# A change to a kernel

A Trainium2 kernel in raw Bass. Each change is traced through the code before it is run; then its result is given, and at the end why.

## The inputs

From the reference program:

~~~python
D_MODEL = 1024
BATCH = 1
SEQ = 512
DEPTH = 2
CHUNK = 64
Q_BLOCK = 128
N_MIXERS = 3
EPS = 1e-6
RET_HEADS = 4
RET_DK = D_MODEL
RET_DV = 2 * D_MODEL
RET_HK = RET_DK // RET_HEADS
RET_HV = RET_DV // RET_HEADS
RET_IN = 2 * RET_DK + 2 * RET_DV
ROPE_BASE = 10000.0
FOX_HEADS = 16
FOX_HD = 64
FOX_W = FOX_HEADS * FOX_HD
FOX_IN = 4 * FOX_W + FOX_HEADS
FOX_FORGET_BIAS = 2.0
GLA_HEADS = 4
GLA_DK = D_MODEL // 2
GLA_DV = D_MODEL
GLA_HK = GLA_DK // GLA_HEADS
GLA_HV = GLA_DV // GLA_HEADS
GLA_RANK = 16
GLA_TAU = 16.0
GLA_IN = 2 * GLA_DK + 2 * GLA_DV + GLA_RANK
MAX_POS_OFFSET = 100000
DEPTH_2 = 1
SB_HEADS = 8
SB_HEAD_DIM = 128
SB_WIDTH = SB_HEADS * SB_HEAD_DIM
SB_BLOCK = 128
GDN_HEADS = 8
GDN_HEAD_DIM = 128
GDN_WIDTH = GDN_HEADS * GDN_HEAD_DIM
GDN_CONV = 4
GDN_CHUNK = 64
PEER_HEADS = 8
PEER_N_KEYS = 128
PEER_N_EXPERTS = PEER_N_KEYS * PEER_N_KEYS
PEER_D_KEY = 256
PEER_HALF = PEER_D_KEY // 2
PEER_TOPK = 16
PEER_TOKEN_BLOCK = 128
def setup_inputs(seed=0):
    out = dict(first_inputs(seed))
    for name, value in second_inputs(seed + 1).items():
        if name != "x":
            out[name + "_2"] = value
    return out
def setup_inputs(seed=0):
    import zlib
    import numpy as np
    out = dict(_drawn_inputs(seed))
    spreads = {}
    factors = {'norm_g': 3.372,
     'fox_b_f': 2.947,
     'fox_q_gain': 8.0,
     'fox_k_gain': 8.0,
     'final_g': 3.359,
     'mix_norm_w_2': 3.047,
     'sb_q_norm_w_2': 26.807,
     'sb_k_norm_w_2': 26.07,
     'gdn_out_norm_w_2': 17.558,
     'ffn_norm_w_2': 26.44}
    for name, (base, spread) in spreads.items():
        noise = np.random.default_rng([zlib.crc32(name.encode()), seed]).standard_normal(out[name].shape)
        drawn = base * np.exp(spread * noise) if base else spread * noise
        out[name] = __import__('jax').numpy.asarray(drawn.astype(out[name].dtype))
    for name, factor in factors.items():
        out[name] = (out[name] * factor).astype(out[name].dtype)
    return out
~~~

## The kernel

This version passes the check below. Parts that the changes do not touch are left out, as marked.

~~~python
import math
from contextlib import ExitStack, contextmanager
import numpy as np
import concourse.bass as bass
import concourse.mybir as mybir
F32 = mybir.dt.float32
F32R = mybir.dt.float32r
BF16 = mybir.dt.bfloat16
I32 = mybir.dt.int32
U32 = mybir.dt.uint32
ALU = mybir.AluOpType
ACT = mybir.ActivationFunctionType
AX = mybir.AxisListType.X
P = 128
S = 512
D = 1024
TT = S // P
KT = D // P
CW = 512
KH = KT // 2
EPS = 1e-6
RET_HEADS, RET_HK, RET_HV, RET_DV = 4, 256, 512, 2048
FOX_HEADS, FOX_HD = 16, 64
SB_HEADS, SB_HD = 8, 128
GDN_HEADS, GDN_HD, CONV = 8, 128, 4
# ... lines 26 to 31 stand in the diff
C_HALF = 256
C_LE = 384
C_LT = 512
C_GT = 640
C_DIAG = 768
C_INV = 896
C_IOTA = 897
C_SEL = 913
C_WIDTH = C_SEL + FOX_HEADS * P
def shape_constants():
    r = np.arange(P)
    c = np.zeros((P, C_WIDTH), np.float32)
    c[:, C_IDENT:C_IDENT + P] = np.eye(P)
    c[:, C_ONES:C_ONES + P] = 1.0
    c[:, C_HALF:C_HALF + P] = (r[:, None] // 64) == (r[None] // 64)
    c[:, C_LE:C_LE + P] = r[:, None] <= r[None]
    c[:, C_LT:C_LT + P] = r[:, None] < r[None]
    c[:, C_GT:C_GT + P] = r[:, None] > r[None]
    c[:, C_DIAG:C_DIAG + P] = np.where(r[None] <= r[:, None], 0.0, NEG)
    c[:, C_INV] = np.float32(10000.0) ** (-np.arange(P, dtype=np.float32) / np.float32(P))
    c[:, C_IOTA:C_IOTA + TOPK] = np.arange(TOPK)
# ... lines 53 to 75 left out
        self.engine, self.sem, self.n, self.base = engine, sem, 0, 0
# ... lines 77 to 89 left out
def build(nc, a, out):
# ... lines 91 to 101 left out
    def sbuf(stack, name, shape, dt=F32, side=None):
        return stack.enter_context(nc.sbuf_tensor(name, shape, dt, side=side))
    raw = [sbuf(ctx, f"weights_raw{h}", [P, KH, CW], side="right") for h in range(2)]
    split_tiles = ctx.enter_context(ExitStack())
    whi = [sbuf(split_tiles, f"weights_high{h}", [P, KH, CW], F32R, side="right") for h in range(2)]
    wlo = [sbuf(split_tiles, f"weights_low{h}", [P, KH, CW], F32R, side="right") for h in range(2)]
# ... lines 108 to 113 left out
    pb = ctx.enter_context(nc.psum_tensor("proj_banks", [P, 4, CW], F32))
# ... lines 115 to 134 left out
    def load(sp, src, c, g, join=True):
        for h in range(2):
            sp.wait_ge(w_split[h], g + 1)
            sp.dma_start(raw[h][:, :, :], src(c, h)).then_inc(w_loaded[h], 16)
            if join:
                join_rows(sp)
    def load_chunks(sp, src, n, then=None):
        g0 = state["g"]
        for c in range(1, n):
            load(sp, src, c, g0 + c)
# ... lines 145 to 160 left out
    def stream(engine, split, n, *segments, ends=False):
        done = 0
        for first, count, body, *linked in list(segments) + [(n, 0, None)]:
            for lo, number, work, link in ((done, first - done, None, ()), (first, count, body, linked)):
# ... lines 165 to 168 left out
                with (link[0].loop(number // 2, link[1]) if link else rounds(engine, number // 2 - peel)) as i:
                    for slot in range(2):
                        split_second(split, lo + slot, i)
                        split_next(split, lo + slot, i)
                        if work is not None:
                            work(i, slot)
                if peel:
                    for slot in range(2):
                        split_second(split, n - 2 + slot)
                        if slot == 0:
                            split_next(split, n - 2)
                        if work is not None:
                            work(number // 2 - 1, slot)
            done = first + count
    def per_tile(engine, first, read):
        g0 = state["g"] + first
        def body(i, slot):
            for t in range(4):
                engine.wait_ge(tile_full[t], i * 2 + (g0 + slot + 2))
                read(i, slot, t).then_inc(tile_free[t], 1)
# ... lines 189 to 195 left out
    def project(pe, first, n, feature_major, act, split_k=False, ready=None):
        g0 = state["g"] + first
        a_hi, a_lo = act
        with rounds(pe, n // 2) as i:
            for slot in range(2):
                opens, closes = not (split_k and slot == 1), not (split_k and slot == 0)
                for h in range(2):
                    pe.wait_ge(w_split[h], i * 2 + (g0 + slot + 2))
                    for t in range(4):
                        if h == 0 and opens:
                            pe.wait_ge(tile_free[t], i * 2 + (g0 + slot + 1))
                        ts = slice(t * P, (t + 1) * P)
                        for k in range(KH):
                            kk = h * KH + k + (KT if split_k and slot else 0)
# ... lines 210 to 218 left out
                            last.then_inc(first_used, 1)
    def project_half(pe, c, h, act, feature_major=True, tiles=range(4), ready=None):
        g = state["g"] + c
        a_hi, a_lo = act
        pe.wait_ge(w_split[h], g + 2)
        for t in tiles:
            if h == 0:
                pe.wait_ge(tile_free[t], g + 1)
            ts = slice(t * P, (t + 1) * P)
            for k in range(KH):
                kk = h * KH + k
                if ready is not None and t == 0:
                    pe.wait_ge(ready, kk + 1)
                w_cols, a_cols = (ts, slice(0, S)) if feature_major else (slice(0, CW), ts)
                last = passes(pb[:, t, :], whi[h][:, k, w_cols], wlo[h][:, k, w_cols], a_hi[:, kk, a_cols],
                              a_lo[:, kk, a_cols], feature_major, h == 0 and k == 0, h == 1 and k == KH - 1)
            if h == 1:
                last.then_inc(tile_full[t], 1)
            elif t == 3:
                last.then_inc(first_used, 1)
    def stage_end(n):
# ... lines 240 to 246 stand in the diff
            self.src, self.parts, self.n = src, parts, n
            self.hi_ready, self.ready = sem(tag + "in_high_ready"), sem(tag + "in_ready")
        def high(self, tiles):
            for k in tiles:
                nc.scalar.copy(self.parts[0][:, k, :], self.src[:, k, :]).then_inc(self.hi_ready, 1)
        def low(self, tiles):
            for k in tiles:
                nc.vector.wait_ge(self.hi_ready, k + 1)
                nc.vector.tensor_tensor(self.parts[1][:, k, :], self.src[:, k, :],
# ... lines 256 to 262 stand in the diff
                                                            sem(tag + "on_y_ready"), sem(tag + "on_squares"),
                                                            sem(tag + "on_y_squares"))
        e_ready, root_done, first_root_done, diag_ready = (sem(tag + "on_e_ready"), sem(tag + "on_root"),
                                                           sem(tag + "on_first_root"), sem(tag + "on_diag_ready"))
        ht_full, ht_read, low_ready = sem(tag + "on_ht_full"), sem(tag + "on_ht_read"), sem(tag + "on_low_ready")
        shift_full, shift_ready = sem(tag + "on_shift_full"), sem(tag + "on_shift_ready")
        z, gain, trash, gy, dg, ss = work
        tiles = 2 * KT if split_k else KT
# ... lines 271 to 277 stand in the diff
            def half_of(half):
                return slice(half * CW, (half + 1) * CW)
            with nc.Block() as block:
                @block.sync
                def _(sp):
                    if x_from is not None:
                        sp.dma_start(x[:, :, :], x_from).then_inc(x_loaded, 16)
                    load(sp, w_src, 1, g0 + 1)
                    sp.wait_ge(inp.ready, tiles)
                    sp.dma_start(gain[:, :], gain_row.partition_broadcast(P)).then_inc(g_loaded, 16)
                    if first is not None:
                        sp.dma_start(first[1][:, :], first[0].partition_broadcast(P)).then_inc(f_loaded, 16)
                    for c in range(2, n):
                        load(sp, w_src, c, g0 + c)
                    load(sp, then, 0, g0 + n)
                @block.tensor
                def _(pe):
                    def half_product(c, h, of):
                        opens, closes = not (split_k and c % 2), not (split_k and c % 2 == 0)
                        pe.wait_ge(w_split[h], g0 + c + 2)
                        for t in of:
                            if h == 0 and opens:
                                pe.wait_ge(tile_free[t], g0 + c + 1)
                            for k in range(KH):
                                kk = h * KH + k + (KT if split_k and c % 2 else 0)
                                if t == 0:
                                    pe.wait_ge(inp.ready, kk + 1)
                                cols = slice(t * P, (t + 1) * P)
                                last = passes(pb[:, t, :], whi[h][:, k, :], wlo[h][:, k, :], inp.parts[0][:, kk, cols],
                                              inp.parts[1][:, kk, cols], False, opens and h == 0 and k == 0,
# ... lines 308 to 324 left out
                    if modulated:
                        for f in range(KT):
                            last = nc.tensor.matmul(pa[:, 0, f:f + 1], gate[0:1, f * P:(f + 1) * P], ones[0:1, 0:1],
# ... lines 328 to 341 left out
                def _(act):
                    def square(t):
                        act.wait_ge(tile_free[t], stored(1))
                        act.wait_ge(inp.ready, tiles)
                        if t:
                            act.wait_ge(sq_done, t)
                            if first is not None:
# ... lines 349 to 351 left out
                        if first is None:
# ... lines 353 to 358 left out
                        nc.scalar.activation(trash[:, :], first[2][:, t, :], ACT.Square, accum_out=ss[:, 1, t:t + 1]
# ... lines 360 to 379 left out
                    inp.high(range(KH))
                    for c in range(n):
                        split_second(high, c)
                        if c == 0:
                            inp.high(range(KH, tiles))
# ... lines 385 to 395 left out
                def _(dve):
                    link = Steps(dve, step)
                    def store(c, t):
# ... lines 399 to 401 left out
                        if gate is None:
                            nc.vector.tensor_tensor(x[:, t, cols], pb[:, t, :], x[:, t, cols], ALU.add
                                                    ).then_inc(tile_free[t], per_half)
                            return
                        link(nc.vector.tensor_tensor(gy[:, t % 2, :], pb[:, t, :],
                                                     gate[:, 2 * D + half * CW:2 * D + (half + 1) * CW], ALU.mult))
                        nc.vector.tensor_tensor(x[:, t, cols], x[:, t, cols], gy[:, t % 2, :], ALU.add
                                                ).then_inc(tile_free[t], per_half)
                    def offset(t):
                        if first is not None:
                            dve.wait_ge(sq_done, t + 1)
                            nc.vector.tensor_scalar(ss[:, 2, t:t + 1], ss[:, 0, t:t + 1], EPS / D, EPS * EPS,
                                                    ALU.mult, ALU.add).then_inc(e_ready, 1)
                    def scales(t):
                        dve.wait_ge(root_done, t + 1)
                        root = ss[:, 5, t:t + 1] if first is not None else roots[:, t:t + 1]
                        link(nc.vector.reciprocal(root, ss[:, 3, t:t + 1]))
                        nc.vector.tensor_scalar_mul(dg[:, t, :], ident, root).then_inc(diag_ready, 1)
                        if first is not None:
                            dve.wait_ge(first_root_done, t + 1)
                            link(nc.vector.reciprocal(roots[:, t:t + 1], ss[:, 4, t:t + 1]))
                    def keep_low(m):
                        dve.wait_ge(ht_read, m + 1)
                        if modulated:
                            for f in range(4):
                                k, cols = 4 * (m % 2) + f, slice(m // 2 * P, (m // 2 + 1) * P)
                                last = nc.vector.scalar_tensor_tensor(
                                    into[1][:, k, cols], pa[:, m % 4, f * P:(f + 1) * P], shift[:, k:k + 1],
                                    into[0][:, k, cols].bitcast(F32), ALU.add, ALU.subtract)
# ... lines 431 to 435 left out
                    inp.low(range(KH))
                    if x_from is not None:
                        dve.wait_ge(x_loaded, 16)
                    for c in range(n):
                        split_second(low, c)
                        if c == 0:
                            inp.low(range(KH, tiles))
                        split_next(low, c)
                        if c == 0:
                            dve.wait_ge(inp.ready, tiles)
                            dve.wait_ge(g_loaded, 16)
                            if modulated:
                                dve.wait_ge(shift_full, 1)
                                nc.vector.tensor_copy(shift, pa[:, 0, 0:KT]).then_inc(shift_ready, 1)
                                nc.vector.scalar_tensor_tensor(gain[:, :], gate[:, D:2 * D], 1.0, gain[:, :],
                                                               ALU.add, ALU.mult).then_inc(gain_ready, 1)
                            elif first is not None:
                                dve.wait_ge(f_loaded, 16)
                                nc.vector.tensor_tensor(gain[:, :], gain[:, :], first[1][:, :], ALU.mult
# ... lines 455 to 476 left out
                def _(pool):
                    pool.wait_ge(inp.ready, tiles)
                    if modulated or first is not None:
# ... lines 480 to 482 left out
                    for half in range(2):
                        cols = half_of(half)
                        for t in range(TT):
                            pool.wait_ge(tile_free[t], stored(half))
                            if first is not None:
                                nc.gpsimd.tensor_tensor(first[2][:, t, cols], x[:, t, cols], first[1][:, cols], ALU.mult
# ... lines 489 to 492 left out
    def retention(mod, gate_row, then, right):
# ... lines 494 to 501 left out
        with ExitStack() as st:
# ... lines 503 to 509 left out
            with ExitStack() as st2:
                parts = input_parts(st2, "h0_", KT)
# ... lines 512 to 523 left out
                scale_sum = mod[:, 2 * D:3 * D]
# ... lines 525 to 527 left out
                def sums(q):
                    if q < 2:
                        return gate_sum[:, q * CW:(q + 1) * CW]
                    return mod[:, (q - 2) * CW:(q - 1) * CW] if q < 6 else gate_sum[:, (q - 6) * CW:(q - 5) * CW]
# ... lines 532 to 553 left out
                with nc.Block() as block:
                    @block.sync
                    def _(sp):
# ... lines 557 to 586 left out
                        sp.dma_start(mod[0:1, 0:2 * D], a["mod_b"][1:2, 0:2 * D]).then_inc(bias_loaded, 16)
# ... lines 588 to 608 left out
                    def _(pool):
                        nc.gpsimd.memset(mod[:, 0:2 * D], 0.0).then_inc(cleared, 1)
# ... lines 611 to 615 left out
                    def _(pe):
# ... lines 617 to 657 left out
                        project_half(pe, 0, 0, parts, tiles=range(0, 2), ready=h_ready)
# ... lines 659 to 661 left out
                        project_half(pe, 0, 0, parts, tiles=range(2, 4))
# ... lines 663 to 673 left out
                    def _(dve):
                        link = Steps(dve, step)
                        def sum_scale(half):
                            c = 2 + half
                            for k in range(KT):
# ... lines 679 to 684 left out
                                last = nc.vector.scalar_tensor_tensor(out_cols, early[c][:, k, :], cols[:, k:k + 1],
                                                                      out_cols, ALU.mult, ALU.add)
                                last.then_inc(sum_ready, 1) if k == KT - 1 else link(last)
                        def affine_columns(half, of_shift, of_scale):
                            ks = slice(4 * half, 4 * half + 4)
                            dve.wait_ge(pc_full, 2 * half + 2)
                            nc.vector.tensor_tensor(shift[:, ks], of_shift, cols[:, KT + 4 * half:KT + 4 * half + 4],
                                                    ALU.add)
                            link(nc.vector.tensor_tensor(scale[:, ks], of_scale,
                                                         cols[:, 2 * KT + 4 * half:2 * KT + 4 * half + 4], ALU.add))
                            link(nc.vector.scalar_tensor_tensor(scale[:, ks], scale[:, ks], 1.0,
                                                                cols[:, 3 * KT + 4 * half:3 * KT + 4 * half + 4],
                                                                ALU.add, ALU.mult))
                        def modulate(k):
                            if k >= 2:
                                dve.wait_ge(h_ready, k - 1)
                            nc.vector.tensor_scalar(tmp[:, k % 2, :], xt[:, k, :], scale[:, k:k + 1], shift[:, k:k + 1],
                                                    ALU.mult, ALU.add).then_inc(tmp_ready, 1)
# ... lines 703 to 706 left out
                        def sum_unit(u):
# ... lines 708 to 717 left out
                            for k in range(KH):
                                last = nc.vector.scalar_tensor_tensor(
                                    sums(q), late[u % 4][:, k, :], cols[:, half * KH + k:half * KH + k + 1], sums(q),
                                    ALU.mult, ALU.add)
                                last.then_inc(unit_done, 1) if k == KH - 1 else link(last)
                        def rotate(c):
                            i, slot = c // 2, c % 2
                            for pair in range(2):
# ... lines 726 to 735 left out
                                to = 4 * (2 * slot + pair) + 2 * i
                                nc.vector.tensor_tensor(qk[:, to, :], t1[:, 0, :], t1[:, 1, :], ALU.subtract)
                                link(nc.vector.tensor_tensor(qk[:, to + 1, :], t1[:, 2, :], t1[:, 3, :], ALU.add))
# ... lines 739 to 748 left out
                        for part in (c1, c2, c3):
                            link(nc.vector.scalar_tensor_tensor(ang[:, :], turn[:, :], -part, ang[:, :],
                                                                ALU.mult, ALU.add))
# ... lines 752 to 758 left out
                        link(nc.vector.tensor_tensor(quarter[:, :], quarter[:, :], turn[:, :], ALU.add))
# ... lines 760 to 796 left out
                    def _(act):
# ... lines 798 to 800 left out
                        def keep(qs):
                            for q in qs:
                                b = (q if q < 2 else q - 2) % 4
                                act.wait_ge(mod_full, q + 1)
                                to = mod[:, 2 * D + q * CW:2 * D + (q + 1) * CW] if q < 2 else sums(q)
# ... lines 806 to 854 left out
            with ExitStack() as st2:
                dec = sbuf(st2, "decay", [P, 2, S])
                sc = sbuf(st2, "ret_st", [P, 2, TT, S])
                bn = sbuf(st2, "ret_bn", [P, 6])
                mv = sbuf(st2, "ret_mv", [P, RET_HEADS * TT, 4])
                nrm = sbuf(st2, "ret_nrm", [P, 2, CW])
# ... lines 861 to 966 left out
            parts = input_parts(right, "h1_", KT, "right")
            output_norm("ret_", ret_out_src, 4, qk, then, parts, work, a["norm_g"][1], gate=mod, modulated=True,
                        split_k=True, x_from=a["x"][0].rearrange("(t p) d -> p t d", p=P))
# ... lines 970 to 974 left out
    def head_norm(tag, tiles, n_tiles, sq_ones, count, columns_of, eps_of_sum=False):
        sq_ready, ss_full, root_ready, scaled, step = (sem(tag + "sq"), sem(tag + "ss"), sem(tag + "hroot"),
                                                       sem(tag + "hscaled"), sem(tag + "hstep"))
        with ExitStack() as st:
            sq = sbuf(st, tag + "hsq", [P, 4, S])
            rt = sbuf(st, tag + "hrt", [P, 8, S])
            with nc.Block() as block:
                @block.scalar
                def _(act):
                    for n0 in range(0, n_tiles, 4):
                        group = range(n0, n0 + 4)
                        for n in group:
                            if n >= 4:
                                act.wait_ge(ss_full, n - 3)
                            nc.scalar.activation(sq[:, n % 4, :], tiles[:, n, :], ACT.Square).then_inc(sq_ready, 1)
# ... lines 990 to 1008 left out
                def _(dve):
                    for n in range(n_tiles):
                        dve.wait_ge(root_ready, n + 1)
                        gain = columns_of(n)
                        nc.vector.scalar_tensor_tensor(tiles[:, n, :], tiles[:, n, :],
                                                       1.0 if gain is None else gain, rt[:, n % 8, :],
                                                       ALU.mult, ALU.mult).then_inc(scaled, 1)
    def forgetting(mod, gate_row, then, parts, right, right2):
# ... lines 1017 to 1020 left out
        with ExitStack() as st:
# ... lines 1022 to 1034 left out
            with ExitStack() as st2:
                sq = sbuf(st2, "fox_sq", [P, 4, S])
# ... lines 1037 to 1039 left out
                wf_r = sbuf(st2, "fox_wf_split", [P, 2, KT, ROWS], F32R)
# ... lines 1041 to 1056 left out
                with nc.Block() as block:
                    @block.sync
                    def _(sp):
                        sp.dma_start(mod[:, 2 * D:3 * D], gate_row[0].partition_broadcast(P)).then_inc(gate_loaded, 16)
# ... lines 1061 to 1148 left out
                    def _(dve):
# ... lines 1150 to 1171 left out
                        nc.vector.tensor_tensor(sel[:, :, :], cst[:, 0:H].unsqueeze(2).broadcast_to([P, H, P]),
                                                cst[:, 32:32 + H].unsqueeze(2).broadcast_to([P, H, P]), ALU.add)
# ... lines 1174 to 1185 left out
                        link(nc.vector.tensor_tensor_scan(ncum[:, :], zf[:, 3, :], zf[:, 0, :], 0.0, ALU.mult, ALU.add))
# ... lines 1187 to 1282 left out
            right.close()
# ... lines 1284 to 1287 left out
            with ExitStack() as st2:
                WIDTH = sum(S - j * P for j in range(TT))
                pt = sbuf(st2, "fox_pt", [P, 2, 2, WIDTH])
                inv = sbuf(st2, "fox_inv", [P, 2, S])
# ... lines 1292 to 1295 left out
                def weights(m, half, j):
                    first = sum(S - jj * P for jj in range(j))
                    return pt[:, m % 2, half, first:first + S - j * P]
# ... lines 1299 to 1363 left out
                            dve.wait_ge(o_full, m + 1)
                            nc.vector.tensor_tensor(sg[down, m, :], sg[down, m, :], pa[down, 3, :], ALU.mult
                                                    ).then_inc(down_read, 1)
                            dve.wait_ge(sums_ready, 2 * m + 1)
                            nc.vector.tensor_tensor(sg[up, m, :], sg[up, m, :], pa[up, 2, :], ALU.mult
                                                    ).then_inc(o_read, 1)
                            dve.wait_ge(sums_ready, 2 * m + 2)
                            nc.vector.reciprocal(inv[:, m % 2, :], inv[:, m % 2, :]).then_inc(inv_ready, 1)
                            dve.wait_ge(inv_ready, m + 1)
                            dve.wait_ge(down_read, m + 1)
                            dve.wait_ge(o_read, m + 1)
                            nc.vector.tensor_tensor(sg[:, m, :], sg[:, m, :], inv[:, m % 2, :], ALU.mult
                                                    ).then_inc(scaled_gate, 1)
            attention.close()
            osb = sbuf(right2[0], "o_sb", [P, SB_HEADS, S], side="right")
            parts = input_parts(right2[1], "h2_", KT, "right")
            z = sbuf(st, "nf_z", [P, TT, D])
            gain, first_gain = mod[:, 0:D], mod[:, D:2 * D]
            trash = sbuf(st, "nf_sq", [P, D])
            gy = sbuf(st, "fox_gy", [P, 2, CW])
            dg = sbuf(st, "nf_diag", [P, TT, P])
# ... lines 1385 to 1391 stand in the diff
        H = SB_HEADS
        q = osb
        final_normed = osb[:, :, :].rearrange("p (t b) n -> p t (b n)", b=2)
        x_scaled = sem("x_scaled")
        with ExitStack() as st:
            k_ = sbuf(st, "sb_k", [P, H, S])
            v = sbuf(st, "sb_v", [P, TT, D])
            gains = sbuf(st, "sb_gains", [P, 3])
            gq_loaded, gk_loaded, g_ready = sem("sb_gq_loaded"), sem("sb_gk_loaded"), sem("sb_gains_ready")
            sq_ready, ss_full, ln_done, root_ready, scaled = (sem("sb_sq_ready"), sem("sb_ss"), sem("sb_ln"),
                                                              sem("sb_root"), sem("sb_scaled"))
            g0 = state["g"]
            with ExitStack() as st2:
                sq = sbuf(st2, "sb_sq", [P, 8, S])
                rt = sbuf(st2, "sb_rt", [P, 8, S])
                def head(i):
                    return q[:, i, :] if i < H else k_[:, i - H, :]
                with nc.Block() as block:
                    @block.sync
                    def _(sp):
                        sp.dma_start(gains[:, 0:1], a["sb_q_norm_w_2"][0].rearrange("(p o) -> p o", o=1)
# ... lines 1413 to 1504 left out
            with ExitStack() as st2:
                B, RING, EXACT = 3, 4, 30.0
                ln1 = sbuf(st2, "sb_ln1", [P, 2, 10 * P])
                soft = sbuf(st2, "sb_soft", [P, 2, 10 * P])
                at_ = sbuf(st2, "sb_a", [P, 2, 10 * P])
                zc = sbuf(st2, "sb_z", [P, RING, 10 * P])
                from_here = sbuf(st2, "sb_from_here", [P, P])
                mask_r, ident_r = sbuf(st2, "sb_mask", [P, P], F32R), sbuf(st2, "sb_ident", [P, P], F32R)
# ... lines 1513 to 1519 left out
                def of_tile(tile_, h, j, first=0):
                    lo = first_of[bank_of[j]] + col_of[j]
                    return tile_[:, h % 2, lo + first * P:lo + S - j * P]
                def part(tile_, h, b, ring=2):
                    return tile_[:, h % ring, first_of[b]:first_of[b] + width[b]]
                with nc.Block() as block:
# ... lines 1526 to 1610 left out
                    def _(dve):
# ... lines 1612 to 1637 left out
                        nc.vector.tensor_tensor(from_here[:, :], cst[:, C_GT:C_GT + P], ident, ALU.add
# ... lines 1639 to 1651 left out
                    def _(pool):
# ... lines 1653 to 1659 left out
                        def sums_so_far(h):
                            for n, j in enumerate((2, 1)):
# ... lines 1662 to 1664 left out
                                nc.gpsimd.tensor_tensor(of_tile(soft, h, j, 1), of_tile(soft, h, j, 1),
                                                        of_tile(soft, h, j + 1), ALU.add).then_inc(acc_ready, 1)
# ... lines 1667 to 1672 left out
    def delta_inputs(parts, qkv, sc, sig, osb, o_away, z_away, then):
# ... lines 1674 to 1677 left out
        with ExitStack() as st:
            pre = sbuf(st, "gdn_pre_conv", [P, 4, S + CONV - 1])
            acc = sig[:, KT:KT + 4, :]
# ... lines 1681 to 1685 left out
            zg = sig[:, 0:KT, :].rearrange("p (t b) n -> p t (b n)", b=2)
# ... lines 1687 to 1707 left out
            with nc.Block() as block:
# ... lines 1709 to 1779 left out
                def _(dve):
# ... lines 1781 to 1797 left out
                    nc.vector.tensor_tensor(tmp[:, 1, :, :], a_in,
                                            row[:, 1, :].unsqueeze(2).broadcast_to([P, GDN_HEADS, TT]), ALU.add
# ... lines 1800 to 1804 left out
                    link(nc.vector.scalar_tensor_tensor(tmp[:, 0, :, :], tmp[:, 1, :, :], 0.0, sc[:, :, 2, :],
                                                        ALU.max, ALU.add))
# ... lines 1807 to 1811 left out
                    def convolve(c, tiles):
                        for t in tiles:
# ... lines 1814 to 1816 left out
                            for tap in range(CONV):
# ... lines 1818 to 1821 left out
                                elif tap < CONV - 1:
                                    link(nc.vector.scalar_tensor_tensor(acc[:, t, :], shifted, wcol, acc[:, t, :],
                                                                        ALU.mult, ALU.add))
                                else:
                                    nc.vector.scalar_tensor_tensor(acc[:, t, :], shifted, wcol, acc[:, t, :],
                                                                   ALU.mult, ALU.add).then_inc(acc_ready, 1)
# ... lines 1828 to 1844 left out
                def _(act):
# ... lines 1846 to 1859 left out
                    def gate_silu(c, tiles):
                        for t in tiles:
# ... lines 1862 to 1913 left out
    def delta_rule(qkv, sc, sig, osb, z_put):
# ... lines 1915 to 1925 left out
        with ExitStack() as st:
            masks = sbuf(st, "inv_masks", [P, LV, P])
            att, kw = (sig[:, j * H:(j + 1) * H, :].rearrange("p h (c n) -> p h c n", c=TT) for j in range(2))
# ... lines 1929 to 1946 left out
            with nc.Block() as block:
# ... lines 1948 to 2119 left out
                def _(dve):
# ... lines 2121 to 2162 left out
                    def corrected(n):
                        c, h = n // H, n % H
                        dve.wait_ge(ks_full, n - H + 1)
                        nc.vector.scalar_tensor_tensor(u[:, h, :], pa[:, n % 3, 0:P], sc[:, h, 4, c:c + 1], vb(h, c),
                                                       ALU.mult, ALU.add).then_inc(u_ready, 1)
                    def next_state(n):
# ... lines 2169 to 2173 left out
                        elif c + 1 < TT:
                            nc.vector.scalar_tensor_tensor(su[:, h, :], su[:, h, :], sc[:, h, 0, c:c + 1], added,
                                                           ALU.mult, ALU.add).then_inc(state_ready, 1)
                        if c == 0:
                            nc.vector.tensor_copy(qh(h, c), pb[:, 1 + n % 3, 0:P]).then_inc(o_ready, 1)
                        else:
                            dve.wait_ge(qs_ready, n - H + 1)
                            nc.vector.tensor_tensor(qh(h, c), qs[:, h, :], pb[:, 1 + n % 3, 0:P], ALU.add
# ... lines 2182 to 2239 left out
    def gates(parts, qkv, sig, osb, ogt, o_away, z_away, then):
# ... lines 2241 to 2246 left out
        with ExitStack() as st:
# ... lines 2248 to 2255 left out
            with nc.Block() as block:
# ... lines 2257 to 2287 left out
                def _(dve):
                    link = Steps(dve, hstep)
                    split_second(low, 0)
                    for t in range(TT):
                        dve.wait_ge(sq_done, t + 1)
                        nc.vector.tensor_reduce(ss[:, 0, t, :], heads(sq[:, t % 2, :]), AX, ALU.add
# ... lines 2294 to 2308 left out
                    for c in range(1, n):
                        split_second(low, c)
                        split_next(low, c)
                        for t in range(2 * c - 4, 2 * c - 2) if c >= 2 else ():
                            dve.wait_ge(tr_full, 2 * t + 1)
                            nc.vector.tensor_copy(ogt[:, 0:4, t * P:(t + 1) * P],
# ... lines 2315 to 2317 left out
                def _(act):
# ... lines 2319 to 2322 left out
                        nc.scalar.activation(heads(sq[:, t % 2, :]), left[:, :, t, :], ACT.Square).then_inc(sq_done, 1)
                    split_next(high, 0)
                    act.wait_ge(ss_ready, TT)
                    nc.scalar.activation(ss[:, 1, :, :], ss[:, 0, :, :], ACT.Sqrt, scale=1.0 / GDN_HD,
                                         bias=eps[:, 0:1]).then_inc(root_ready, 1)
                    for c in range(n):
                        if c:
                            split_second(high, c)
                            split_next(high, c)
                        for t in range(2 * c - 4, 2 * c - 2) if c >= 2 else ():
                            act.wait_ge(tr_full, 2 * t + 2)
                            nc.scalar.copy(ogt[:, 4:8, t * P:(t + 1) * P],
                                           pa[:, (2 * t + 1) % 4, :].rearrange("p (f c) -> p f c", f=4)
                                           ).then_inc(odd_read, 1)
                        for t in range(4):
                            act.wait_ge(tile_full[t], g0 + c + 2)
                            nc.scalar.activation(sig[:, 4 * c + t, :], pb[:, t, :], ACT.Sigmoid
                                                 ).then_inc(tile_free[t], 1)
            stage_end(n)
    def merge(sig, osb, osb_tile, right, ogt, x_from, then):
        n = D // CW
# ... lines 2344 to 2352 stand in the diff
                        load_chunks(sp, w, n, following)
                    @block.tensor
                    def _(pe):
                        project(pe, 0, n, True, inp.parts, ready=inp.ready)
                    @block.scalar
                    def _(act):
                        inp.high(range(KH))
                        split_second(high, 0)
                        inp.high(range(KH, KT))
                        split_next(high, 0)
                        split_second(high, 1)
                        split_next(high, 1)
                    @block.vector
                    def _(dve):
                        per_chunk = per_tile(dve, 0, read)
                        inp.low(range(KH))
                        split_second(low, 0)
                        inp.low(range(KH, KT))
                        split_next(low, 0)
                        per_chunk(0, 0)
                        split_second(low, 1)
                        split_next(low, 1)
# ... lines 2375 to 2396 stand in the diff
        n = 2 * D // CW
        H, NQ, HK, GE = PEER_HEADS, 2 * PEER_HEADS, PEER_HEADS * TOPK, 4
        PRE = 16
        SETS = PRE // GE
        NG = HK // GE
        HALF = HK // 2
        eidx = sbuf(st, "eidx", [P, TT, HK], I32)
        gate = sbuf(st, "egate", [P, TT, HK])
        sc = sbuf(st, "peer_sc", [P, TT, NQ, P])
        sc2 = sbuf(st, "peer_sc2", [P, 2, P])
        v12 = sbuf(st, "peer_v", [P, NQ, TOPK])
        i12 = sbuf(st, "peer_i", [P, NQ, TOPK], U32)
        cand = sbuf(st, "peer_cand", [P, TOPK * TOPK])
        cand2 = sbuf(st, "peer_cand2", [P, TOPK * TOPK])
        vals = sbuf(st, "peer_vals", [P, H, TOPK])
        cidx = sbuf(st, "peer_cidx", [P, H, TOPK], U32)
        part = sbuf(st, "peer_part", [P, HALF], U32)
        partf = sbuf(st, "peer_partf", [P, HALF])
        i12f = sbuf(st, "peer_if", [P, H, TOPK])
        hot = sbuf(st, "peer_hot", [P, HALF, TOPK])
        ef = sbuf(st, "peer_ef", [P, 2, HALF])
# ... lines 2418 to 2440 left out
        def top_pairs(h):
            link(nc.vector.tensor_tensor(cand[:, :].rearrange("p (i j) -> p i j", i=TOPK),
                                         v12[:, 2 * h, :].unsqueeze(2).broadcast_to([P, TOPK, TOPK]),
                                         v12[:, 2 * h + 1, :].unsqueeze(1).broadcast_to([P, TOPK, TOPK]), ALU.add))
# ... lines 2445 to 2449 left out
        def experts(t, first, heads=4):
            hs, n_of = slice(first, first + heads), heads * TOPK
            last = nc.vector.tensor_tensor(
                gate[:, t, first * TOPK:first * TOPK + n_of].rearrange("p (h k) -> p h k", k=TOPK),
                vals[:, hs, :], vals[:, hs, 0:1].broadcast_to([P, heads, TOPK]), ALU.subtract)
            if (first + heads) % 4 == 0:
                last.then_inc(top_ready, 1)
            link(nc.vector.tensor_copy(i12f[:, 0:2 * heads, :], i12[:, 2 * first:2 * first + 2 * heads, :]))
            flat = cidx[:, hs, :].rearrange("p h k -> p (h k)")
            by_head = i12f[:, 0:2 * heads, :].rearrange("p (h s) k -> p h s k", s=2)
            for table, (shift, op) in enumerate(((4, ALU.logical_shift_right), (TOPK - 1, ALU.bitwise_and))):
# ... lines 2461 to 2468 left out
                link(nc.vector.tensor_reduce(ef[:, table, 0:n_of], hot[:, 0:n_of, :], AX, ALU.add))
            link(nc.vector.scalar_tensor_tensor(ef[:, 0, 0:n_of], ef[:, 0, 0:n_of], float(PEER_KEYS), ef[:, 1, 0:n_of],
                                                ALU.mult, ALU.add))
            nc.vector.tensor_copy(eidx[:, t, first * TOPK:first * TOPK + n_of], ef[:, 0, 0:n_of]).then_inc(eidx_ready, 1)
        def softmax(t, half):
            nc.vector.wait_ge(e_ready, 2 * t + half + 1)
            g3 = gate[:, t, half * HALF:(half + 1) * HALF].rearrange("p (h k) -> p h k", k=TOPK)
            link(nc.vector.tensor_reduce(den[:, 0, :], g3, AX, ALU.add))
            link(nc.vector.reciprocal(den[:, 1, :], den[:, 0, :]))
            link(nc.vector.tensor_tensor(g3, g3, den[:, 1, :].unsqueeze(2).broadcast_to([P, 4, TOPK]), ALU.mult))
        def exponentials(t, half):
            nc.scalar.wait_ge(top_ready, 2 * t + half + 1)
            part_of = gate[:, t, half * HALF:(half + 1) * HALF]
            nc.scalar.activation(part_of, part_of, ACT.Exp).then_inc(e_ready, 1)
        gelu_done, coef_ready, diag_ready, v_used, y_added = (
            sem("gelu_done"), sem("coef_ready"), sem("diag_ready"), sem("v_used"),
            sem("y_added"))
        dot_done, h_placed = sem("dot_done"), sem("peer_h_placed")
        x_back = [sem(f"x_back{t}") for t in range(TT)]
        out_stored = [sem(f"out_stored{t}") for t in range(TT)]
        LAST = TT * NG - 1
        SEGMENTS = ((0, 2), (2, 4))
        with ExitStack() as st2:
            kt_ = sbuf(st2, "peer_keys_t", [P, NQ, P])
        right.close()
# ... lines 2494 to 2499 stand in the diff
            k1_loaded, k2_loaded, kt_full, kt_read, s_full = (sem("keys1_loaded"), sem("keys2_loaded"),
                                                              sem("keys_t_full"), sem("keys_t_read"),
                                                              sem("peer_s_full"))
            dots = sbuf(st2, "dots", [P, SETS, GE])
            coef = sbuf(st2, "coef", [P, SETS, GE])
            diag = spare[:, 0:4, :].rearrange("p s (e n) -> p s e n", e=GE)
            def hp(t):
                return (pb[:, 0:2, :] if t % 2 else pa[:, 2:4, :]).rearrange("p b n -> p (b n)")
            def sums(t, half):
                return pb[:, 2 + half, :] if t % 2 else pa[:, half, :]
            def pair(s, e):
                flat = lambda ap: ap.rearrange("p b n -> p (b n)")
                slot = s * GE + e
                if slot in (7, 8):
                    return flat(raw[slot - 7][:, :, :])
                if slot < 5:
                    return flat((ur0[:, 0:2, :], ur0[:, 2:4, :], spare[:, 4:8, :], h3[:, 0:2, :], h3[:, 2:4, :])[slot])
                return flat((x[:, 0:2, :], x[:, 2:4, :], None, None, over_split[:, 2:4, :], over_split[:, 6:8, :],
                             over_parts[:, 0:2, :], over_parts[:, 4:6, :], over_parts[:, 2:4, :],
                             over_parts[:, 6:8, :], over_split[:, 0:2, :])[slot - 5])
            def u_row(s, e):
# ... lines 2521 to 2523 left out
            with nc.Block() as block:
# ... lines 2525 to 2557 left out
                def _(pe):
# ... lines 2559 to 2577 left out
                    for c in range(1, n):
                        project_half(pe, c, 0, parts, tiles=range(0, 2))
                        scores(c - 1)
                        project_half(pe, c, 0, parts, tiles=range(2, 4))
# ... lines 2582 to 2591 left out
                def _(dve):
# ... lines 2593 to 2610 left out
                    def scores_of(t, g, rows=(0, GE)):
                        for e in range(*rows):
                            dve.wait_ge(pair_loaded[g % SETS][e], 16 * ((t * NG + g) // SETS + 1))
                            nc.vector.tensor_tensor_reduce(
                                out=u_row(g % SETS, e), in0=u_row(g % SETS, e), in1=hp(t),
                                scale=1.0, scalar=0.0, op0=ALU.mult, op1=ALU.add,
# ... lines 2617 to 2626 left out
                    def weights_of(t, g, lo=0, hi=GE, segment=0):
                        dve.wait_ge(gelu_done, t * NG + g + 1 + segment)
                        nc.vector.tensor_tensor(coef[:, g % SETS, lo:hi], coef[:, g % SETS, lo:hi],
                                                gate[:, t, g * GE + lo:g * GE + hi], ALU.mult).then_inc(coef_ready, 1)
                    def add_rows(t):
                        dve.wait_ge(v_used, PRE + (t + 1) * NG * GE)
                        dve.wait_ge(x_back[t], 16)
                        for half in range(2):
                            cols = slice(half * CW, (half + 1) * CW)
                            last = nc.vector.tensor_tensor(xr[:, cols], xr[:, cols],
                                                           sums(t, half), ALU.add)
# ... lines 2638 to 2752 left out
    with ctx:
# ... lines 2754 to 2759 left out
        with ExitStack() as st:
            mod = sbuf(st, "mod", [P, 3 * D])
            parts = retention(mod, gate_row, columns(a["fox_w_in"][0]), h1_tiles)
            osb, parts = forgetting(mod, gate_row, columns(a["w_in_2"][0]), parts, h1_tiles, (osb_tile, h2_tiles))
        recycle_semaphores()
        stick_breaking(parts, osb, x_away, columns(a["w_in_2"][0], 3 * D))
        with ExitStack() as st:
            sig = sbuf(st, "sig", [P, 2 * KT, S])
            with ExitStack() as st2:
                qkv = sbuf(st2, "gdn_qkv", [P, 3 * GDN_HEADS, S])
                sc = sbuf(st2, "gdn_cols", [P, GDN_HEADS, 5, TT])
                z_put = delta_inputs(parts, qkv, sc, sig, osb, o_away, z_away, columns(a["w_in_2"][0], 7 * D + 2 * GDN_HEADS))
                delta_rule(qkv, sc, sig, osb, z_put)
                ogt = x[:, :, :].rearrange("p t (b n) -> p (t b) n", b=2)
                gates(parts, qkv, sig, osb, ogt, o_away, z_away, columns(a["w_branch_sb_2"][0]))
            h2_tiles.close()
            parts, h3 = merge(sig, osb, osb_tile, h3_tiles, ogt, x_away, columns(a["peer_w_q_2"][0]))
            recycle_semaphores()
            peer(st, parts, h3_tiles, h3, sig[:, 0:KT, :], x_away, h_away)
_INS = ["x", "c", "positions", "mod_w", "mod_b", "norm_g", "ret_w_in", "ret_w_out", "fox_w_in", "fox_b_f",
        "fox_q_gain", "fox_k_gain", "fox_w_out", "final_g", "mix_norm_w_2", "w_in_2", "sb_q_norm_w_2",
# ... lines 2781 to 2791 left out
    given.update(consts=consts, decay=decay, inv_masks=inv_masks)
# ... lines 2793 to 2800 left out
~~~

## The check

Each version is built for the chip and then run in the instruction-level simulator with its race detector on. The run must end, and the outputs must be finite and agree with the reference within bounds. A version can fail by a data race, a semaphore race, a deadlock, NaN or inf, wrong values, a read of memory that it has not written, or a refusal by the build. The simulator fills memory that was never written with NaN and refuses most reads of bytes that still belong to an earlier tile.

## Change 1, to the kernel above

~~~diff
--- before.py
+++ after.py
@@ -26,6 +26,7 @@
 PEER_HEADS, PEER_KEYS, TOPK = 8, 128, 16
 NEG = -1.0e30
 JOIN_PIECES = 128
+H3_LEAD = 160
 JOIN_ROWS = PEER_KEYS * PEER_KEYS * 2 // JOIN_PIECES
 C_IDENT = 0
 C_ONES = 128
@@ -240,7 +241,9 @@
         state["g"] += n
     def at(i, slot, t, n=1):
         return bass.ds(i * 8 + (slot * 4 + t), n)
-    def input_parts(st, tag, tiles, side=None):
+    def input_parts(st, tag, tiles, side=None, lead=0):
+        if lead:
+            sbuf(st, tag + "lead", [P, lead // 4], side=side)
         return tuple(sbuf(st, tag + part, [P, tiles, S], F32R, side) for part in ("high", "low"))
     class InputSplit:
         def __init__(self, tag, src, parts, n):
@@ -256,7 +259,7 @@
                                         self.parts[0][:, k, :].bitcast(F32), ALU.subtract
                                         ).then_inc(self.ready, 1)
     def output_norm(tag, w_src, n, src, then, into, work, gain_row, gate=None, modulated=False, first=None,
-                    split_k=False, x_from=None):
+                    split_k=False, x_from=None, lead=0):
         step, x_loaded, g_loaded, f_loaded = (sem(tag + "on_out_step"), sem(tag + "on_x_loaded"), sem(tag + "on_gain_loaded"),
                                               sem(tag + "on_first_gain_loaded"))
         gain_ready, z_ready, y_ready, sq_done, y_sq_done = (sem(tag + "on_gain_ready"), sem(tag + "on_z_ready"),
@@ -271,7 +274,7 @@
         per_half = n // 2
         shift = ss[:, 6:8, :].rearrange("p j t -> p (j t)") if modulated else None
         with ExitStack() as st:
-            inp = InputSplit(tag, src, input_parts(st, tag + "in_", tiles), tiles)
+            inp = InputSplit(tag, src, input_parts(st, tag + "in_", tiles, lead=lead), tiles)
             g0 = state["g"]
             def stored(half):
                 return g0 + (half + 1) * per_half - 1 + 2
@@ -1385,7 +1388,7 @@
             ss = sbuf(st, "nf_ss", [P, 6, TT])
             y = osb[:, :, :].rearrange("p (t b) n -> p t (b n)", b=2)
             output_norm("fox_", then_out, 2, sg, then, parts, (z, gain, trash, gy, dg, ss), a["mix_norm_w_2"][0],
-                        gate=mod, first=(a["final_g"], first_gain, y))
+                        gate=mod, first=(a["final_g"], first_gain, y), lead=192)
         return osb, parts
     def stick_breaking(parts, osb, x_away, then):
         n = 3 * D // CW
@@ -2344,9 +2347,9 @@
         w_gdn, w_out = columns(a["w_branch_gdn_2"][0]), columns(a["w_out_2"][0])
         w_sb = columns(a["w_branch_sb_2"][0])
         mstep = sem("merge_step")
-        def branch(tag, src, w, following, read):
+        def branch(tag, src, w, following, read, lead):
             with ExitStack() as st2:
-                inp = InputSplit(tag, src, input_parts(st2, tag + "in_", KT), KT)
+                inp = InputSplit(tag, src, input_parts(st2, tag + "in_", KT, lead=lead), KT)
                 with nc.Block() as block:
                     @block.sync
                     def _(sp):
@@ -2375,22 +2378,22 @@
                         per_chunk(0, 1)
             stage_end(n)
         branch("sb_branch_", osb, w_sb, w_gdn, lambda i, slot, t: nc.vector.tensor_tensor(
-            sig[:, 4 * slot + t, :], sig[:, 4 * slot + t, :], pb[:, t, :], ALU.mult))
+            sig[:, 4 * slot + t, :], sig[:, 4 * slot + t, :], pb[:, t, :], ALU.mult), 32)
         osb_tile.close()
         link = Steps(nc.vector, mstep)
         def add(i, slot, t):
             m = 4 * slot + t
             link(nc.vector.tensor_tensor(sig[:, KT + m, :], sig[:, KT + m, :], pb[:, t, :], ALU.mult))
             return nc.vector.tensor_tensor(sig[:, m, :], sig[:, m, :], sig[:, KT + m, :], ALU.add)
-        branch("gdn_branch_", ogt, w_gdn, w_out, add)
-        parts = input_parts(right, "h3_", KT, "right")
+        branch("gdn_branch_", ogt, w_gdn, w_out, add, 160)
+        parts = input_parts(right, "h3_", KT, "right", lead=H3_LEAD)
         with ExitStack() as st:
             z = sig[:, KT:2 * KT, :].rearrange("p (t b) n -> p t (b n)", b=2)
             gain, trash = (sbuf(st, "n3_" + k, [P, D]) for k in ("gain", "sq"))
             dg = sbuf(st, "n3_diag", [P, TT, P])
             ss = sbuf(st, "n3_ss", [P, 6, TT])
             output_norm("merge_", w_out, n, sig, then, parts, (z, gain, trash, None, dg, ss), a["ffn_norm_w_2"][0],
-                        x_from=x_from)
+                        x_from=x_from, lead=64)
         return parts, z
     def peer(st, parts, right, h3, spare, x_away, h_away):
         assert state["joined"] == JOIN_PIECES
@@ -2494,6 +2497,7 @@
         split_tiles.close()
         with ExitStack() as st2:
             over_split = sbuf(st2, "rows_over_split", [P, 8, D], side="right")
+            sbuf(st2, "rows_over_lead", [P, H3_LEAD // 4], side="right")
             over_parts = sbuf(st2, "rows_over_parts", [P, 8, D], side="right")
             qt = spare[:, 0:4, :]
             keys = ur0[:, 0:NQ * P // D, :].rearrange("p j (q n) -> p (j q) n", n=P)
~~~

### Trace

1. Hunks in order.
 - `H3_LEAD = 160` is a new module constant.
 - `input_parts` gains `lead=0`. When it is non-zero, `sbuf(st, tag + "lead", [P, lead // 4], side=side)` is allocated before the high and low tiles.
 - `output_norm` gains `lead=0` and passes it to the `tag + "in_"` parts.
 - The `fox_` call passes `lead=192`.
 - `branch` gains a positional `lead`. The calls pass 32 and 160.
 - The `h3_` parts are allocated with `lead=H3_LEAD` on the right. `merge_` passes `lead=64`.
 - `peer` allocates `rows_over_lead`, `[P, H3_LEAD // 4]`, between `over_split` and `over_parts`.
 - No instruction, wait, increment, PSUM bank or loop changes.

2. Python form of the calls. The `sb_branch_` call now ends `ALU.mult), 32)`. The first parenthesis closes `tensor_tensor` and the last closes `branch`, so 32 is the sixth argument and not part of the lambda. `branch("gdn_branch_", ogt, w_gdn, w_out, add, 160)` also has six arguments for `(tag, src, w, following, read, lead)`. The `ret_` call of `output_norm` and the calls that build `h0_`, `h1_` and `h2_` leave `lead` at 0, so they allocate as before.

3. Shapes and names of the new tensors. 192, 32, 160 and 64 bytes give `[P,48]`, `[P,8]`, `[P,40]` and `[P,16]` in fp32, each with two dimensions and 128 partitions. Every size is a multiple of 32 bytes, so the F32R tiles after them move by a whole number of elements and keep the 4-byte start that the Trainium skill's SBUF page requires. The names are `fox_in_lead`, `sb_branch_in_lead`, `gdn_branch_in_lead`, `h3_lead`, `merge_in_lead` and `rows_over_lead`; no two are equal. `sbuf` takes `side` by keyword and `side=None` is its own default.

4. Does any instruction read a lead, which nobody writes? The result of `sbuf(st, tag + "lead", ...)` is not bound to a name, and the returned tuple still has exactly `"high"` and `"low"`. In `peer` the call is a bare statement too. Every operand goes through `parts[0]`, `parts[1]`, `over_split` or `over_parts`. Closed: no access pattern names lead bytes.

5. Which old bytes do the moved parts now cover, and is their last use finished? For `fox_in_`, `inp.high` writes `parts[0]` from the start of a block, with no wait on former owners. The bytes come from left-side tiles released earlier, `attention.close()` being the nearest release. The tiles `z`, `trash`, `gy`, `dg` and `ss` are allocated after that and before `inp`, so `inp` already lay in released space, and 192 bytes extend it only at its far end. The work on the released tiles sits in an earlier `nc.Block()`. The DMA carried past a block end is seen in `load(sp, then, 0, g0 + n)`, whose target is `raw[h]` on the right and not these bytes. What a block's end orders is not printed. The only bytes exposed in addition are the last 192 of `parts[1]`, and `low` writes them after `hi_ready`.

6. The branches. `inp` is inside `with ExitStack() as st2`, so 32 + 32768 bytes are released after the first branch, and 160 + 32768 then start at the same left position. The second branch's `high` writes land on the first branch's high tile, displaced by 128 bytes. Could the first branch's matmuls still be reading it? `per_chunk` waits on `tile_full[t]` for both chunks inside the first block, and the increment comes from the closing matmul of each tile. The Trainium skill's TensorE page says matmuls start and complete in program order, so the tile's earlier reads are done by then, and the second branch's parts are written in a later block. The displacement of 128 bytes makes tile k overlap old tiles k and k+1, but all old tiles are finished. Closed. `merge_in_` comes after the same kind of release, with `gain`, `trash` and `dg` allocated below it.

7. The `h3_` parts on the right. On that side the tiles stand in the order `raw`, `whi`, `wlo`, then the released `osb` and `h2_` space. `h2_tiles.close()` runs before `merge`, and `osb_tile.close()` runs after the first branch, which is the last reader of `osb`. `h3_` is allocated after both. Lead plus parts is 160 + 32768 bytes, inside the former 16384 + 32768. The first writes of h3 come in `output_norm`, a block after the second branch. Closed.

8. The riskiest aliasing: `peer`. `right.close()` releases the lead and the h3 parts; the lead was put on the same stack `right`, so it leaves with them. `split_tiles.close()` releases four tiles of 4·512·4 = 8192 bytes, 32768 in all. `over_split`, `[P,8,D]`, is 8·1024·4 = 32768 and refills exactly that span. Before the change `over_parts`, 32768 bytes, then refilled the h3 high and low tiles, 2·16384.

9. With a 160-byte h3 lead and nothing in `peer`, `over_parts` would stand 160 bytes off: one pair would cross from high to low, so an early row load could overwrite parts still in use. The new `rows_over_lead` has `H3_LEAD // 4` = 40 fp32, that is 160 bytes, allocated after `over_split` on the same side. The sequence is split span, 160, parts span in both layouts, whichever way that side grows. Any rounding of the lead applies equally at the same base. The pairs `over_parts[:, 0:2]`, `2:4`, `4:6` and `6:8` therefore cover the same quarter of the same part as before. The waits that guard these loads are left out, but their relation of tile to row is unchanged. Closed.

10. Space at `fox_`. Visible bytes: x 16384, constants 913 columns 3652 (if `C_SEL` on is not resident), raw 16384, split 32768, osb 16384, h2 32768, z 16384, trash 4096, gy 4096, dg 2048, ss 96, sg 16384, mod 12288, inputs 32768, in total 206500. Against about 208 KiB that leaves about 6300 before the change and about 6100 after it. Some tiles are not printed, so this is not a full total.

11. Space in `peer` while `kt_` is live together with split and h3. Constants 3652, sig 32768, x 16384, raw 16384, split 32768 and h3 32768 make 134724. The printed peer tiles `eidx` to `ef` make 48640 (`sc` 32768, `hot` 4096). `ur0`, whose rows 0 to 3 are indexed, is 16384 if it is its own tile, and `kt_` is 8192. The sum is 207940, or 208100 with the lead. If `xr` is a separate 4096-byte row it is 212196, which still leaves about 600 bytes for small columns such as `den`. The declarations in lines 2418 to 2440 are left out, so the total cannot be finished; a refusal here is possible, but no printed line shows one. At `merge_` the sum is near 175000 bytes, far from the limit.

12. Weighing. The arithmetic of every instruction and every semaphore count is unchanged; only addresses move. The riskiest access is the row load into `over_parts`, and `sbuf(st2, "rows_over_lead", [P, H3_LEAD // 4], side="right")` restores its match with the h3 parts. The remaining doubt is the narrow space in `peer`, where growth is 160 bytes. The forecast is a pass, with a refusal for space as the alternative.

Verdict before the run: it passes the check (chance of passing: 88 in 100).

### Result

The version passed the check. It also gave the right result on a Trainium2 chip.

## Why change 1 passed

A near version failed with a data race:

~~~text
RaceCondition: Single-core race (core 0)
WRITE(rows_over_parts) without proper synchronization with prior op READ(h3_low) which is PE instruction #7212, but this WRITE is only synchronized with PE instructions through #7199. The current op is SDMA packets on SWDGE queue 0 (qPoolDynamic) engines 0,1,2,3,4,5,6,7,8,9,10,11,12,13,14,15 (#11 on engine 0).
Prior Instruction I-14536 :  PE Matmult out=[dt.float32@proj_banks_set+512:[[2048, 128], [1, 512]]] in=[dt.float32r@h3_low_set+2048:[[4096, 128], [1, 512]], dt.float32r@weights_high1_set+128:[[2048, 128], [1, 128]]] start_tensor_calc=False stop_tensor_calc=False tile_size=(128, 128) tile_position=(0, 0) 
[cut]
~~~

From that version to this one:

~~~diff
--- before.py
+++ after.py
@@ -27,4 +27,5 @@
 NEG = -1.0e30
 JOIN_PIECES = 128
+H3_LEAD = 160
 JOIN_ROWS = PEER_KEYS * PEER_KEYS * 2 // JOIN_PIECES
 C_IDENT = 0
@@ -2386,5 +2387,5 @@
             return nc.vector.tensor_tensor(sig[:, m, :], sig[:, m, :], sig[:, KT + m, :], ALU.add)
         branch("gdn_branch_", ogt, w_gdn, w_out, add, 160)
-        parts = input_parts(right, "h3_", KT, "right", lead=160)
+        parts = input_parts(right, "h3_", KT, "right", lead=H3_LEAD)
         with ExitStack() as st:
             z = sig[:, KT:2 * KT, :].rearrange("p (t b) n -> p t (b n)", b=2)
@@ -2497,4 +2498,5 @@
         with ExitStack() as st2:
             over_split = sbuf(st2, "rows_over_split", [P, 8, D], side="right")
+            sbuf(st2, "rows_over_lead", [P, H3_LEAD // 4], side="right")
             over_parts = sbuf(st2, "rows_over_parts", [P, 8, D], side="right")
             qt = spare[:, 0:4, :]
~~~

The place most easily broken is the reuse of the h3 bytes in `peer`. `over_split` refills the 32768 bytes of the split tiles. `sbuf(st2, "rows_over_lead", [P, H3_LEAD // 4], side="right")` then takes 160 bytes, matching the lead before `h3_high` and `h3_low`, so `over_parts` lies exactly on their 32768 bytes. Each 8192-byte pair then covers four whole 2048-byte tiles, one half of one part.

The near version had the 160-byte h3 lead but no `rows_over_lead`. Its message names a WRITE to `rows_over_parts` against a READ of `h3_low_set+2048` with `weights_high1_set`. At 512 elements a tile that is k = 4, the first tile of half 1. If the right side grows downward (inferred), the pair `over_parts[:, 0:2, :]` covered bytes 160 to 8352 of `h3_low`, 160 of them in k = 4. This pair is the likely writer; the message does not name the slice. The load was synchronized only through PE #7199, while the read is #7212.

The rule, from the code and the message: a load released after half the matmuls may cover only that half's tiles. The wait itself is not printed. The version passed in the simulator and, separately, on the chip.

The trace in hindsight. Steps 8 and 9 decided it: equal 160-byte leads keep rows on parts. Step 9's explanation of the danger, "one pair would cross from high to low", misses the reported crossing: READ(h3_low) at element 2048 is k = 4, so the likely pair crossed from half 0 to half 1 inside `h3_low`. Step 9's "the same quarter of the same part" is also wrong: a pair is 8192 of a part's 16384 bytes, so it covers half of a part. The sums recount: 206500 bytes at `fox_`, 212196 in `peer` with the assumed `xr`, about 600 left. The pass settles the space doubt of steps 10 and 11. Steps 5 to 7 rested on unprinted block-end ordering, and step 9 on left-out waits.

To carry over. When padding shifts a tile whose bytes are later refilled under another name, check that the refilling tile shifts by the same amount, down to the sub-tiles that each early load's wait covers.
